# A change to a kernel

A Trainium2 kernel in Tile. Each change is traced through the code before it is run; then its result is given, and at the end why.

## The inputs

From the reference program:

~~~python
D_MODEL = 1024
BATCH = 1
SEQ = 512
DEPTH = 2
DEC_BATCH = 8
DEC_SEQ = 4
PAST_LEN = 1024
PAGE_SIZE = 128
WINDOW = 128
SWA_BLOCK = WINDOW
HD_A = 64
HQ_A = 8
HKV_A = 2
G_A = HQ_A // HKV_A
H_B = 4
DK_B = 64
DV_B = 128
GATE_RANK = 16
GATE_TAU = 16.0
GLA_CHUNK = 64
CONV_W = 3
D_FF = ((8 * D_MODEL // 3 + 127) // 128) * 128
N_EVEN = (DEPTH + 1) // 2
N_ODD = DEPTH // 2
EPS = 1e-6
SPLIT_EVEN = (HQ_A * HD_A, HKV_A * HD_A, HKV_A * HD_A, H_B * DK_B, H_B * DK_B, H_B * DV_B, H_B * DV_B, GATE_RANK)
D_IN_EVEN = sum(SPLIT_EVEN)
D_MIX_EVEN = HQ_A * HD_A + H_B * DV_B
kernel_name = "hybrid_swa_gla_shortconv_convffn_step"
_drawn_inputs = setup_inputs
def setup_inputs(seed: int = 0) -> dict:
    key = jax.random.key(seed)
    ks = jax.random.split(key, 24)
    f32 = jnp.float32
    D = D_MODEL
    F2 = 2 * D_FF
    def nrm(k, shape, scale):
        return jax.random.normal(k, shape, f32) * scale
    return {
        "x_prompt": nrm(ks[0], (BATCH, SEQ, D), 1.0),
        "x_sample": nrm(ks[1], (DEC_BATCH, DEC_SEQ, D), 1.0),
        "cache_swa_k": nrm(ks[2], (N_EVEN, DEC_BATCH, WINDOW, HKV_A, HD_A), 1.0),
        "cache_swa_v": nrm(ks[3], (N_EVEN, DEC_BATCH, WINDOW, HKV_A, HD_A), 1.0),
        "state_gla": nrm(ks[4], (N_EVEN, DEC_BATCH, H_B, DK_B, DV_B), 0.5),
        "state_conv": nrm(ks[5], (N_ODD, DEC_BATCH, CONV_W - 1, D), 1.0),
        "state_ffn": nrm(ks[6], (DEPTH, DEC_BATCH, CONV_W - 1, F2), 1.0),
        "norm_mix_pre": 1.0 + nrm(ks[7], (DEPTH, D), 0.05),
        "norm_mix_post": 1.0 + nrm(ks[8], (DEPTH, D), 0.05),
        "norm_ffn_pre": 1.0 + nrm(ks[9], (DEPTH, D), 0.05),
        "norm_ffn_post": 1.0 + nrm(ks[10], (DEPTH, D), 0.05),
        "w_in_even": nrm(ks[11], (N_EVEN, D, D_IN_EVEN), D ** -0.5),
        "w_gate_up": nrm(ks[12], (N_EVEN, GATE_RANK, H_B * DK_B), GATE_RANK ** -0.5),
        "b_gate": nrm(ks[13], (N_EVEN, H_B * DK_B), 0.1),
        "attn_sinks": nrm(ks[14], (N_EVEN, HQ_A), 0.5),
        "gla_norm": 1.0 + nrm(ks[15], (N_EVEN, H_B * DV_B), 0.05),
        "w_out_even": nrm(ks[16], (N_EVEN, D_MIX_EVEN, D), D_MIX_EVEN ** -0.5),
        "w_in_odd": nrm(ks[17], (N_ODD, D, 3 * D), D ** -0.5),
        "conv_w_odd": nrm(ks[18], (N_ODD, CONV_W, D), CONV_W ** -0.5),
        "w_out_odd": nrm(ks[19], (N_ODD, D, D), D ** -0.5),
        "ffn_up": nrm(ks[20], (DEPTH, D, F2), D ** -0.5),
        "ffn_conv_w": nrm(ks[21], (DEPTH, CONV_W, F2), CONV_W ** -0.5),
        "ffn_conv_b": nrm(ks[22], (DEPTH, F2), 0.02),
        "ffn_down": nrm(ks[23], (DEPTH, D_FF, D), D_FF ** -0.5),
    }
def setup_inputs(seed=0):
    import zlib
    import numpy as np
    out = dict(_drawn_inputs(seed))
    spreads = {}
    factors = {}
    for name, (base, spread) in spreads.items():
        noise = np.random.default_rng([zlib.crc32(name.encode()), seed]).standard_normal(out[name].shape)
        drawn = base * np.exp(spread * noise) if base else spread * noise
        out[name] = __import__('jax').numpy.asarray(drawn.astype(out[name].dtype))
    for name, factor in factors.items():
        out[name] = (out[name] * factor).astype(out[name].dtype)
    return out
~~~

## The kernel

This version passes the check below. Parts that the changes do not touch are left out, as marked.

~~~python
from contextlib import ExitStack
import numpy as np
import concourse.bacc as _bacc
import concourse.bass as bass
import concourse.tile as tile
from concourse import mybir
from concourse._compat import with_exitstack
from concourse.bass_utils import run_bass_kernel_spmd as _run
from concourse.masks import make_identity
F32 = mybir.dt.float32
F32R = mybir.dt.float32r
U32 = mybir.dt.uint32
AF = mybir.ActivationFunctionType
ALU = mybir.AluOpType
AX = mybir.AxisListType
P = 128
D = 1024
NC = D // P
TP = 512
NB, NT = 8, 4
TS = NB * NT
T = TP + TS
HALF = ((0, 256), (256, 288))
W = 128
HD = 64
F = 2816
FC = F // P
C2 = 2 * FC
PARTS = (4, 4, 4, 4, 2, 4)
RAW, PLAIN = 5, 6
UN = 4 * P
MID = T // 2
GLV = (64, 32, 16, 8, 4, 2, 1)
EPS = 1e-6
NEG = -1e30
AW = 568
SLOPES = [2.0 ** (-(i + 1)) for i in range(8)]
QA, KA, VA, QB, KB, VB, RB, GLR = 0, 512, 640, 768, 1024, 1280, 1792, 2304
def _constants():
    qi = np.arange(P)[:, None]
    sj = np.arange(2 * P)[None, :]
    dist = P + qi - sj
    ok = (dist >= 0) & (dist <= W)
    ndist = np.where(ok, -dist, 2.0 * NEG).astype(np.float32)
    rows = np.arange(P)
    n4, h, t = rows // 32, (rows // 4) % 8, rows % 4
    sl = np.array(SLOPES)[h]
    dbias = np.full((P, 2, P + TS), NEG, np.float32)
    for g in range(2):
        n = 4 * g + n4
        dc = W + t[:, None] - np.arange(P)[None, :]
        dbias[:, g, :P] = np.where(dc <= W, -sl[:, None] * dc, NEG)
        m = np.arange(TS)[None, :]
        dn = t[:, None] - (m % 4)
        dbias[:, g, P:] = np.where((m // 4 == n[:, None]) & (dn >= 0), -sl[:, None] * dn, NEG)
    hsel = (h[:, None] == np.arange(8)[None, :]).astype(np.float32)
    nsl = np.broadcast_to(-np.array(SLOPES)[None, :], (P, 8))
    j = np.arange(P)[:, None]
    i = np.arange(P)[None, :]
    tri = [(j <= i) / 16.0, (j > i) / 16.0]
    masks = []
    for hh in GLV:
        masks.append((j // (2 * hh) == i // (2 * hh)) & (j % (2 * hh) < hh) & (i % (2 * hh) >= hh))
    masks.append(j == i)
    blk = j // 4 == i // 4
    strii = [blk & (j <= i), blk & (j > i)]
    cat = np.concatenate(tri + masks, axis=1).astype(np.float32)
    small = np.concatenate([s[:, :32] / 16.0 for s in strii] + [(j // 4 == np.arange(8)[None, :])], axis=1)
    return (
        np.concatenate([ndist, dbias.reshape(P, -1), hsel, nsl], axis=1).astype(np.float32),
        np.concatenate([cat, small], axis=1).astype(np.float32),
    )
CA_N = 256 + 2 * (P + TS) + 16
CB_N = 10 * P + 32 * 2 + 8
@with_exitstack
def tile_hybrid_step(
    ctx,
    tc,
    x_prompt,
    x_sample,
    cache_k,
    cache_v,
    state_gla,
    state_conv,
    state_ffn,
    norm_mix_pre,
    norm_mix_post,
    norm_ffn_pre,
    norm_ffn_post,
    w_in_even,
    w_gate_up,
    b_gate,
    attn_sinks,
    gla_norm,
    w_out_even,
    w_in_odd,
    conv_w_odd,
    w_out_odd,
    ffn_up,
    ffn_conv_w,
    ffn_conv_b,
    ffn_down,
    const_a,
    const_b,
    y_prompt,
    y_sample,
    swa_k_p,
    swa_v_p,
    gla_p,
    conv_p,
    ffn_p,
    swa_k_s,
    swa_v_s,
    gla_s,
    conv_s,
    ffn_s,
):
    nc = tc.nc
    V, S, G, PE = nc.vector, nc.scalar, nc.gpsimd, nc.tensor
    cpool = ctx.enter_context(tc.tile_pool(name="cpool", bufs=1))
    apool = ctx.enter_context(tc.tile_pool(name="apool", bufs=48))
    wpool = ctx.enter_context(tc.tile_pool(name="wpool", bufs=10))
    kpool = ctx.enter_context(tc.tile_pool(name="kpool", bufs=2))
    hpool = ctx.enter_context(tc.tile_pool(name="hpool", bufs=6))
    vpool = ctx.enter_context(tc.tile_pool(name="vpool", bufs=8))
    pg = ctx.enter_context(tc.tile_pool(name="pg", bufs=5, space=bass.MemoryType.PSUM))
    px = ctx.enter_context(tc.tile_pool(name="px", bufs=3, space=bass.MemoryType.PSUM))
    uid = [0]
    def nm(s):
        uid[0] += 1
        return f"{s}{uid[0]}"
    def at(dt=F32, w=T, s="a"):
        return apool.tile([P, w], dt, tag="a", name=nm(s))
    def tt(w=T, s="t"):
        return apool.tile([P, w], F32, tag="t", name=nm(s), bufs=10)
    def sm_(w=256, s="m"):
        return hpool.tile([P, w], F32, tag="h", name=nm(s))
    def pst(s="ps"):
        return px.tile([P, 512], F32, tag="px", name=nm(s))
    def ht():
        return hpool.tile([P, 288], F32, tag="h", name=nm("h"))
    def vt_(n, s="v"):
        return vpool.tile([P, n], F32, tag="v", name=nm(s))
    def bc_mid(ap2, n):
        return ap2.unsqueeze(1).to_broadcast([ap2.shape[0], n, ap2.shape[1]])
    ident = cpool.tile([P, P], F32, tag="ident", name="ident")
    make_identity(nc, ident)
    ones = cpool.tile([P, 1], F32, tag="ones", name="ones")
    V.memset(ones, 1.0)
    warm = cpool.tile([P, 1], F32, tag="warm", name="warm")
    S.activation(warm, ones, AF.Square)
    mhalf = cpool.tile([P, 8], F32, tag="mhalf", name="mhalf")
    V.memset(mhalf, -0.5)
    def transpose(out, in_):
        k = in_.shape[0]
        PE.transpose(out, in_, ident[:k, :k])
    units = []
    wready = []
    hold = []
    vhold = []
    def raw_tile():
        return wpool.tile([P, UN], F32, tag="wr", name=nm("wr"), bufs=11)
    def prepare(upto, eng=V):
        while len(wready) <= min(upto, len(units) - 1):
            load = units[len(wready)]
            src = load()
            wl = wpool.tile([P, UN], F32R, tag="wl", name=nm("wl"))
            wh = wpool.tile([P, UN], F32R, tag="wh", name=nm("wh"))
            ins = S.activation(wh, src, AF.Copy)
            in_turn("hi", ins)
            if hold:
                behind(ins, hold[0])
            ins = eng.tensor_tensor(wl, src, wh.bitcast(F32), ALU.subtract)
            in_turn("lo" if eng is V else "lo_g", ins)
            if vhold and eng is V:
                behind(ins, vhold[0])
            if load in packed_units:
                wk, lk = (t.rearrange("p (k c) -> p k c", k=4) for t in (wh, wl))
                eng.tensor_copy(wk[:, :, 16:32], lk[:, :, 0:16])
            wready.append((wh, wl))
    packed_units = []
    turn = {}
    def in_turn(what, ins):
        if what in turn:
            behind(ins, turn[what])
        turn[what] = ins
    def unit(w, r0, c0, nkb=4):
        def load():
            wr = raw_tile()
            ins = nc.sync.dma_start(
                wr.rearrange("p (k c) -> p k c", k=nkb),
                w[r0 : r0 + nkb * P, c0 : c0 + UN // nkb].rearrange("(k p) c -> p k c", p=P),
            )
            in_turn("load", ins)
            return wr
        return load
    def cols(w, c0):
        return [unit(w, r0, c0) for r0 in (0, 4 * P)]
    def down(w, r0, nkb):
        if nkb == 8:
            return [u for m in range(NC) for u in cols(w, m * P)]
        step = 4 // nkb
        return [unit(w, r0, m * P, nkb) for m in range(0, NC, step)]
    def quads(w, c1, c2):
        t = {}
        def load(k, r0, c0):
            t[k] = unit(w, r0, c0)()
        def more(k, src):
            in_turn("sum", G.dma_start(t[k], src, accum_op=ALU.add))
        def rows(k, r0, c0):
            src = w[r0 : r0 + 4 * P, c0 : c0 + P].rearrange("(k p) c -> p k c", p=P)
            in_turn("sum", G.dma_start(t[k].rearrange("p (k c) -> p k c", k=4), src, accum_op=ALU.add))
        def first():
            load("a", 0, c1)
            load("s1", 0, c2)
            rows("s1", 4 * P, c2)
            load("s2", 0, c1)
            more("s2", t["s1"])
            load("b", 4 * P, c1)
            load("s3", 0, c1)
            rows("s3", 0, c2)
            load("s4", 4 * P, c1)
            more("s4", t["s2"])
            load("d", 4 * P, c2)
            return t["a"]
        return [first] + [lambda k=k: t[k] for k in ("s2", "s1", "b", "s3", "s4", "d")]
    nxt = [0]
    def mm3(ps, w, i, xh, xl, kb, n, sl, first, last, packed=False):
        wh, wl = w
        wh, wl = wh[:, i * P : i * P + P], wl[:, i * P : i * P + P]
        ins = PE.matmul(ps[:, :n], lhsT=wh, rhs=xh[kb][:, sl], start=first, stop=False, skip_group_check=True)
        for f in fences:
            f[0] -= 3 * n / 2400.0
            if f[0] < 0.0:
                behind(ins, f[1])
        PE.matmul(ps[:, :n], lhsT=wh, rhs=xl[kb][:, sl], start=False, stop=last and packed, skip_group_check=True)
        if not packed:
            PE.matmul(ps[:, :n], lhsT=wl, rhs=xh[kb][:, sl], start=False, stop=last, skip_group_check=True)
    fences = []
    def behind(ins, first):
        tc.add_manual_dep(
            ins.ins,
            first.ins.name,
            mybir.DependencyInfo(mybir.DependencyClass.NoSync, mybir.DependencyReason.DATA),
            reason="issue order",
        )
    def fence(ins, us):
        fences.append([us, ins])
    late = []
    def run(jobs, order, ahead=4, hook=None, tick=None, spare=()):
        base = nxt[0]
        nkb = jobs[0][0]
        per = 2 if nkb == 2 else 1
        nu = max(1, nkb // 4)
        nxt[0] += nu * len(jobs) // per
        def at_unit(j, kb):
            if per == 2:
                return base + j // 2, kb * 2 + j % 2
            return base + j * nu + kb // 4, kb % 4
        for grp in order:
            prepare(at_unit(max(j for j, _ in grp), nkb - 1)[0] + ahead)
            pss = []
            for j, hf in grp:
                pss.append(pst() if (j, hf) in spare else pg.tile([P, 512], F32, tag="pg", name=nm("pg")))
            for kb in range(nkb):
                if hook:
                    hook(kb)
                for (j, hf), ps in zip(grp, pss):
                    _, xh, xl, ev, *packed = jobs[j]
                    t0, n = HALF[hf]
                    u, i = at_unit(j, kb)
                    mm3(ps, wready[u], i, xh, xl, kb, n, slice(t0, t0 + n), kb == 0, kb == nkb - 1, *packed)
            while late and grp[0][1] == 1:
                late.pop(0)()
            for (j, hf), ps in zip(grp, pss):
                jobs[j][3](hf, ps)
            if tick:
                tick()
    def product(ps, xs, first, ahead=8):
        u = nxt[0]
        nxt[0] += 1
        prepare(u + ahead)
        xh, xl = zip(*xs)
        for kb in range(4):
            mm3(ps, wready[u], kb, xh, xl, kb, MID, slice(0, MID), first and kb == 0, kb == 3)
    def halves(n):
        return [[(j, hf)] for j in range(n) for hf in range(2)]
    def seq(n, j0=0):
        return [[(j, 0), (j, 1)] for j in range(j0, j0 + n)]
    def load_rows(parts):
        n = sum(r for _, r in parts)
        rows = tt(w=P, s="rows")
        k = 0
        for src, r in parts:
            nc.scalar.dma_start(rows[k : k + r, :], src)
            k += r
        return rows, n
    def to_cols(dst, rows, n):
        ps = pst()
        transpose(ps[:, :n], rows[:n, :])
        S.activation(dst, ps[:, :n], AF.Copy)
    def rstd_half(ss, bc, hf, lag=None):
        ps = pst()
        t0, n = HALF[hf]
        starts = (0, 128) if hf == 0 else (256, 384, T - P)
        k = len(starts)
        for i, s0 in enumerate(starts):
            ins = PE.matmul(ps[:, i : i + 1], lhsT=ss[:, s0 : s0 + P], rhs=ones, start=True, stop=True)
        if lag:
            fence(ins, lag[0])
        r = vt_(8, "r")
        V.tensor_scalar(r[:, :k], ps[:, :k], 1.0 / D, EPS, ALU.mult, ALU.add)
        G.tensor_tensor(r[:, :k], r[:, :k], mhalf[:, :k], ALU.pow)
        pb = ps[:, 16 : 16 + n]
        for i, s0 in enumerate(starts):
            lhs = r[:, i : i + 1].to_broadcast([P, P])
            if i == 2:
                ins = PE.matmul(pb[:, 256:288], lhsT=lhs, rhs=ident[:, 96:128], start=True, stop=True)
            else:
                ins = PE.matmul(pb[:, i * P : (i + 1) * P], lhsT=lhs, rhs=ident, start=True, stop=True)
        if lag:
            fence(ins, lag[1])
        S.activation(bc[:, t0 : t0 + n], pb, AF.Copy)
    xres = [cpool.tile([P, T], F32, tag=f"x{c}", name=f"xres{c}") for c in range(NC)]
    wi = w_in_even[0]
    def load_qa(c, r0):
        def load():
            wr = raw_tile()
            wv = wr.rearrange("p (k c) -> p k c", k=4)
            for kv in range(2):
                o = QA + 256 * kv + 64 * c
                nc.sync.dma_start(
                    wv[:, :, kv * 64 : kv * 64 + 64],
                    wi[r0 : r0 + 4 * P, o : o + 64].rearrange("(k p) c -> p k c", p=P),
                )
            return wr
        return load
    def load_glr(r0):
        def load():
            wr = raw_tile()
            G.memset(wr, 0.0)
            ins = nc.sync.dma_start(
                wr.rearrange("p (k c) -> p k c", k=4)[:, :, :16],
                wi[r0 : r0 + 4 * P, GLR : GLR + 16].rearrange("(k p) c -> p k c", p=P),
            )
            in_turn("load", ins)
            return wr
        packed_units.append(load)
        return load
    def load_out_even(m):
        def load():
            wr = raw_tile()
            for kv in range(2):
                nc.sync.dma_start(
                    wr.rearrange("p (k c) -> p k c", k=4)[kv * 64 : kv * 64 + 64, :, :],
                    w_out_even[0][256 * kv : 256 * kv + 256, m * P : m * P + P].rearrange("(c p) m -> p c m", p=64),
                )
            return wr
        return load
    units += cols(wi, KB)
    units += [load_glr(0), load_glr(4 * P)]
    for o in (KB + P, QB, QB + P, VB, VB + P, VB + 2 * P, VB + 3 * P, VA, KA):
# ... lines 363 to 369 left out
    def ffn_order():
        yield "raw", 0, RAW
        c0, done = 0, RAW
        for pi, n in enumerate(PARTS):
            upto = FC if pi >= len(PARTS) - 2 else max(RAW, c0 + n + 2) if pi else RAW
            for c in range(done, upto):
                yield "plain" if c < PLAIN else "pair", c, 1
            done = max(done, upto)
            yield "down", c0, n
            c0 += n
    def ffn_units(l):
        for kind, c, n in ffn_order():
            if kind == "down":
                units.extend(down(ffn_down[l], c * P, n))
            elif kind != "pair":
                for k in range(c, c + n):
                    units.extend(cols(ffn_up[l], k * P) + cols(ffn_up[l], F + k * P))
            else:
                units.extend(quads(ffn_up[l], c * P, F + c * P))
# ... lines 389 to 394 left out
    gv = cpool.tile([P, 92], F32, tag="gv", name="gv")
    xts = []
    def load_x(g):
        xt = []
        for hf in range(2):
            xt.append(wpool.tile([P, 2, 256], F32, tag="wh" if hf == 0 else "wl", name=nm("xt")))
            src = x_prompt[0].rearrange("(j p) d -> p j d", p=P)
            ins = nc.sync.dma_start(xt[hf], src[:, 2 * hf : 2 * hf + 2, g * 256 : g * 256 + 256])
            in_turn("load", ins)
        xts.append(xt)
    def load_unit(i):
        load, t = units[i], units[i]()
        units[i] = lambda: t
        if load in packed_units:
            packed_units.append(units[i])
# ... lines 410 to 423 left out
    def gcol(kind, l, c):
        k = kind * 16 + l * 8 + c
        return gv[:, k : k + 1]
    def new_x():
        return [at(F32R, s="xh") for _ in range(NC)], [at(F32R, s="xl") for _ in range(NC)]
    def split(h, lo, src, sl, g=None):
        if g is None:
            S.activation(h, src, AF.Copy)
            return V.tensor_tensor(lo, src, h.bitcast(F32), ALU.subtract)
        else:
            S.activation(h, src, AF.Copy, scale=g)
            V.scalar_tensor_tensor(lo, src, g, h.bitcast(F32), ALU.mult, ALU.subtract)
    def accum_sq(ss, src, c, sl, eng=None, after=None):
        if c == 0:
            S.activation(ss[:, sl], src, AF.Square)
        else:
            q = ht()
            n = sl.stop - sl.start
            S.activation(q[:, :n], src, AF.Square)
            eng = eng or (V if c == NC - 1 else G)
            ins = eng.tensor_tensor(ss[:, sl], ss[:, sl], q[:, :n], ALU.add)
            if after is not None:
                behind(ins, after)
            return ins
# ... lines 448 to 462 left out
    LAG_X = ((0.5, 2.0), (1.5, 3.0))
    xss = at(s="ss")
    def x_hook(kb):
        if kb == 0:
            x_chunk(0)
        for hf in range(2):
            t0, n = HALF[hf]
            accum_sq(xss, xres[kb][:, t0 : t0 + n], kb, slice(t0, t0 + n))
        if kb + 1 < NC:
            x_chunk(kb + 1)
# ... lines 473 to 485 left out
    LATER = 3
    EARLY = 5
    class Post:
        def __init__(self, kind, l, nxt_kind, nxt_l):
            self.kind, self.l, self.nk, self.nl = kind, l, nxt_kind, nxt_l
            self.m = [at(s="m") for _ in range(NC)]
            self.ss = self.bc = None
            self.cnt = [0, 0]
        def ev(self, m, first=True, last=True):
            def f(hf, ps):
                t0, n = HALF[hf]
                sl = slice(t0, t0 + n)
                if first:
                    self.out = S.activation(self.m[m][:, sl], ps[:, :n], AF.Copy)
                else:
                    V.tensor_tensor(self.m[m][:, sl], self.m[m][:, sl], ps[:, :n], ALU.add)
                if last:
                    src = ps[:, :n] if first else self.m[m][:, sl]
                    if self.ss is None:
                        self.ss, self.bc = at(s="pss"), at(s="pbc")
                    self.square(self.cnt[hf], src, hf, sl)
                    self.collect(m, hf, sl)
                    self.cnt[hf] += 1
                    if self.cnt[hf] == NC:
                        self.finish(hf)
            return f
        def square(self, m, src, hf, sl):
            self.total = accum_sq(self.ss, src, m, sl)
        def collect(self, m, hf, sl):
            pass
# ... lines 516 to 536 left out
            def chain(ins):
                if order:
                    behind(ins, order[-1])
                order.append(ins)
            def scaled(c):
                m = self.m[c][:, sl]
                chain(V.scalar_tensor_tensor(m, m, gcol(self.kind, self.l, c), self.bc[:, sl], ALU.mult, ALU.mult))
            def add(c):
                x = xres[c][:, sl]
                chain(V.tensor_tensor(x, x, self.m[c][:, sl], ALU.add))
                if self.nk is not None:
                    S.activation(self.xh[c][:, sl], x, AF.Copy, scale=gcol(self.nk, self.nl, c))
            def low(c):
                if self.nk is None:
                    return
                g, x = gcol(self.nk, self.nl, c), xres[c][:, sl]
                h, lo = self.xh[c][:, sl].bitcast(F32), self.xl[c][:, sl]
                if hf == 0 and c >= LATER:
                    self.later.append(lambda: V.scalar_tensor_tensor(lo, x, g, h, ALU.mult, ALU.subtract))
                else:
                    chain(V.scalar_tensor_tensor(lo, x, g, h, ALU.mult, ALU.subtract))
# ... lines 558 to 568 left out
        def next_norm(self, hf, cs, after=None):
            t0, n = HALF[hf]
            sl = slice(t0, t0 + n)
            for c in cs:
                accum_sq(self.nss, xres[c][:, sl], c, sl, V, after)
            if cs[-1] < NC - 1:
                return
            if hf == 0:
                rstd_half(self.nss, self.nbc, 0)
            else:
                late.append(lambda: rstd_half(self.nss, self.nbc, 1))
    class Final(Post):
        BLOCKS = (256, 384)
        def turn(self, pool, src, g, t0):
            ps = pool.tile([P, 512], F32, tag=pool.name, name=nm("pt"))
            for k in range(4):
                transpose(ps[:, k * P : k * P + P], src[4 * g + k][:, t0 : t0 + P])
            return ps
        def block(self, t, c):
            k = (c % 2) * P + (c // 2) * TS
            return t[:, k : k + TS]
        def turn_sample(self, pool, src):
            ps = pool.tile([P, 512], F32, tag=pool.name, name=nm("pt"))
            for k in (0, P):
                transpose(ps[:, k : k + P], src[:, k : k + P])
            return ps
        def begin(self):
            self.x = []
            for t0 in self.BLOCKS:
                x = at(w=512, s="xt")
                V.tensor_copy(x, self.turn(px, xres, 0, t0))
                self.x.append([x])
            xs, self.ms = tt(w=256, s="xs"), tt(w=256, s="ms")
            for c in range(NC):
                G.tensor_copy(self.block(xs, c), xres[c][:, TP:T])
            self.xs = at(w=256, s="xt")
            S.activation(self.xs, self.turn_sample(px, xs)[:, :256], AF.Copy)
        def square(self, m, src, hf, sl):
            if hf == 0 or m < NC - 2:
                accum_sq(self.ss, src, m, sl)
                return
            q = ht()
            self.sq = S.activation(q, src, AF.Square)
            self.total = V.tensor_tensor(self.ss[:, sl], self.ss[:, sl], q, ALU.add)
        def scaled_out(self, m):
            gain = gcol(self.kind, self.l, m)
            sl = slice(256, TP)
            V.tensor_scalar(self.block(self.ms, m), self.m[m][:, TP:T], gain, None, ALU.mult)
            ins = S.activation(self.m[m][:, sl], self.m[m][:, sl], AF.Copy, scale=gain)
            if m >= NC - 2:
                behind(ins, self.sq)
# ... lines 620 to 632 left out
        def out_first(self, g, after):
            for j in range(2):
                ps = self.turn(px, xres, g, j * P)
                o = tt(w=512, s="o")
                if after:
                    behind(V.tensor_copy(o, ps), after[j])
                else:
                    S.activation(o, ps, AF.Copy)
                (nc.sync if j == 0 else nc.scalar).dma_start(
                    y_prompt[0, j * P : j * P + P, g * 512 : g * 512 + 512], o
                )
        def finish(self, hf):
# ... lines 645 to 649 left out
            ps = pg.tile([P, 512], F32, tag="pg", name=nm("pt"))
# ... lines 651 to 675 left out
    def even_mixer(xh, xl, bc, post):
# ... lines 677 to 684 left out
        U, L = cb0[:, 0:P], cb0[:, P : 2 * P]
# ... lines 686 to 688 left out
        sink = cpool.tile([P, 8], F32, tag="sink", name="sink")
        nsink = cpool.tile([P, 8], F32, tag="nsink", name="nsink")
        srow = cpool.tile([P, 2], F32, tag="srow", name="srow")
# ... lines 692 to 710 left out
        def sl_(hf):
            t0, n = HALF[hf]
            return slice(t0, t0 + n), n
        def ev_to(get, scale=None, rows=P):
            def f(hf, ps):
                sl, n = sl_(hf)
                dst = get()
                if scale is None:
                    V.tensor_tensor(dst[:rows, sl], ps[:rows, :n], bc[:rows, sl], ALU.mult)
                else:
                    V.scalar_tensor_tensor(dst[:rows, sl], ps[:rows, :n], scale, bc[:rows, sl], ALU.mult, ALU.mult)
            return f
        raw = []
        def ev_raw(get, rows=P):
            def f(hf, ps):
                sl, n = sl_(hf)
                dst = get()[:rows, sl]
                hold[:] = [S.activation(dst, ps[:rows, :n], AF.Copy)]
                raw.append((hf, dst, bc[:rows, sl]))
            return f
        def ev_list(lst, i, scale=None):
            def get():
                if lst[i] is None:
                    lst[i] = at(s="ev")
                return lst[i]
            return ev_to(get, scale)
        def ev_rb(c):
            def f(hf, ps):
                sl, n = sl_(hf)
                if sr[c] is None:
                    sr[c] = at(s="sr")
                V.tensor_tensor(sr[c][:, sl], ps[:, :n], bc[:, sl], ALU.mult)
                S.activation(sr[c][:, sl], sr[c][:, sl], AF.Silu)
                S.activation(sr[c][:, sl], sr[c][:, sl], AF.Copy, scale=gv[:, 64 + c : 65 + c])
            return f
# ... lines 746 to 748 left out
        def split_oa(hf):
            sl, _ = sl_(hf)
            for c in range(4):
                hh, hl = ohl(c)
                split(hh[:, sl], hl[:, sl], oa[c][:, sl], None)
        def ohl(c):
            if oh[c] is None:
                oh[c], ol[c] = at(F32R, s="oh"), at(F32R, s="ol")
            return oh[c], ol[c]
# ... lines 758 to 788 left out
        def cumsums():
# ... lines 790 to 792 left out
            for hb in range(2):
# ... lines 794 to 807 left out
                e = cpool.tile([P, 12], F32, tag=f"eb{hb}", name=nm("eb"))
# ... lines 809 to 846 left out
        def halfs(t, h):
            return t.rearrange("p (n s h) -> p n s h", s=2, h=h)
        def level_exps(h, n):
            es = []
            for hb in range(2):
                e = tt(s="e")
                bv, ev = halfs(st["b"][hb][:, :n], h), halfs(e[:, :n], h)
                ref = bv[:, :, 0, h - 1 : h].to_broadcast([P, n // (2 * h), h])
                V.tensor_tensor(ev[:, :, 0, :], ref, bv[:, :, 0, :], ALU.subtract)
                V.tensor_tensor(ev[:, :, 1, :], bv[:, :, 1, :], ref, ALU.subtract)
                S.activation(e[:, :n], e[:, :n], AF.Exp)
                es.append(e)
            return es
# ... lines 860 to 917 left out
            def merge(dst, ps, mask, par, k):
                m = halfs(mask, h)[:, :, 1, :]
                V.copy_predicated(
                    dst.rearrange("p (k n s h) -> p k n s h", k=k, s=2, h=h)[:, :, :, 1, :],
                    m.unsqueeze(1).to_broadcast([m.shape[0], k, m.shape[1], h]).bitcast(U32),
                    ps.rearrange("p (k r n h) -> p k r n h", k=k, r=2, h=h)[:, :, par],
                )
# ... lines 925 to 985 left out
        def head_out(o, m, t0, pool=px):
            pt = pool.tile([P, 512], F32, tag=pool.name, name=nm("pt"))
# ... lines 988 to 1012 left out
        def gla_chunk(j):
# ... lines 1014 to 1039 left out
            pS = pg.tile([P, 512], F32, tag="pg", name=nm("pS"))
# ... lines 1041 to 1238 left out
            def p_t(kv):
                for hf in range(o0 // P, 2):
                    ps = pst()
                    for c in range(4):
                        transpose(ps[:, c * P : c * P + P], sv[kv * 4 + c][:, hf * P : hf * P + P])
                    pts[kv, hf] = tt(w=512, s="pt")
                    S.activation(pts[kv, hf], ps, AF.Copy)
# ... lines 1246 to 1262 left out
        def decode():
            KT = [tt(w=512, s="KT") for _ in range(2)]
# ... lines 1265 to 1284 left out
            K = P + TS
# ... lines 1286 to 1310 left out
            V.reciprocal(sm, sm)
            for g in range(2):
                V.tensor_scalar(s3[:, g, :], s3[:, g, :], sm[:, g : g + 1], None, ALU.mult)
            yield
            ps = pst()
            for g in range(2):
                transpose(ps[:, g * P : g * P + P], s3[:, g, 0:P])
                transpose(ps[:TS, 256 + g * P : 256 + g * P + P], s3[:, g, P:K])
            pt = tt(w=512, s="dpt")
            S.activation(pt[:, :256], ps[:, :256], AF.Copy)
            V.tensor_copy(pt[:TS, 256:], ps[:TS, 256:])
            yield
            po = pst()
            PE.matmul(po[:, :256], lhsT=st["nv"][:TS, 0:P], rhs=pt[:TS, 256:512], start=True, stop=False)
            for n in range(NB):
                PE.matmul(
                    po[:, n * 32 : n * 32 + 32],
                    lhsT=vc[n // 4][:, n % 4, :],
                    rhs=pt[:, n * 32 : n * 32 + 32],
                    start=False,
                    stop=n == NB - 1,
                )
            p5 = po[:, :256].rearrange("p (n k c t) -> p n k c t", n=NB, k=2, c=4)
            for c in range(4):
                for kv in range(2):
                    r = slice(64 * kv, 64 * kv + 64)
                    V.tensor_copy(oa[c][r, TP:T].rearrange("p (n t) -> p n t", t=4), p5[r, :, kv, c, :])
        kb[0] = at(s="ev")
        jobs = [(8, xh, xl, ev_raw(lambda: kb[0])), (8, xh, xl, ev_raw(lambda: glrT, rows=64), True)]
        jobs += [(8, xh, xl, ev_list(kb, 1))]
        jobs += [(8, xh, xl, ev_list(qb, i, 0.125)) for i in range(2)]
        jobs += [(8, xh, xl, ev_list(vb, c)) for c in range(4)]
        jobs += [(8, xh, xl, ev_to(lambda: va)), (8, xh, xl, ev_to(lambda: ka))]
        jobs += [(8, xh, xl, ev_list(qa, c)) for c in range(4)]
        jobs += [(8, xh, xl, ev_rb(c)) for c in range(4)]
        pos = [0]
        threads = []
        def tick():
            for g in list(threads):
                if next(g, 1) is not None:
                    threads.remove(g)
        pace = [1.0, 0.0]
        def paced():
            pace[1] += pace[0]
            while pace[1] >= 1.0 - 1e-6:
                pace[1] -= 1.0
                tick()
        def step(n, rate=1.0, hook=None):
            js = jobs[pos[0] : pos[0] + n]
            pos[0] += n
            pace[0] = rate
            if hook:
                run(js, [[(j, hf) for j in range(n) for hf in range(2)]], 4, hook)
            else:
                run(js, halves(n), 6, tick=paced)
        def drain():
            while threads:
                tick()
        def gla():
            st["on"] = []
            yield from vtoks()
            for j in range(4):
                gla_chunk(j)
                yield
            yield from gla_sample()
        ticks = [0]
        def attention():
            blocks = [attn_block(b) for b in range(4)]
            for b in range(5):
                for k in range(3):
                    if b < 4:
                        next(blocks[b])
                    if b > 0:
                        next(blocks[b - 1], 0)
                    ticks[0] += 1
                    yield
        step(2, hook=x_hook)
        for hf in range(2):
            rstd_half(xss, bc, hf, LAG_X[hf])
            for h, dst, b in raw:
                if h == hf:
                    G.tensor_tensor(dst, dst, b, ALU.mult)
        load_norms()
        even_consts()
        step(2)
        hold.clear()
        threads.append(gates())
        step(2)
        drain()
        threads.append(cumsums())
        step(2)
        drain()
        threads.append(levels())
        step(4, 2.0)
        drain()
        g = gla()
        threads.append(g)
        threads.append(kv_tok())
        step(4, 1.0)
        threads.append(attention())
        step(2, 1.0)
        heads = [0]
        def head(n):
            while heads[0] < min(n, len(st["on"])):
                for _ in head_out(*st["on"][heads[0]]):
                    pass
                heads[0] += 1
        started = [head_out(*st["on"][i], pg) for i in range(2)]
        for _ in range(3):
            for h in started:
                next(h)
        heads[0] = 2
        step(1, 1.0)
        for h in started:
            next(h)
        groups = [0]
        def second():
            paced()
            groups[0] += 1
            if groups[0] >= 2:
                head(5)
            if groups[0] == 8:
                while g in threads:
                    if next(g, 1) is not None:
                        threads.remove(g)
                head(5)
                pace[0] = 0.75
            if groups[0] == 4:
                threads.append(decode())
        pace[0] = 1.25
        run([(4, oh[4:], ol[4:], post.ev(m, True, False)) for m in range(8)], ALL8, tick=second)
        while ticks[0] < 9:
            tick()
        ffn_rows(0)
        split_oa(0)
        groups[0] = 0
        def third():
            paced()
            groups[0] += 1
            if groups[0] == 5:
                drain()
                split_oa(1)
        pace[0] = 1
        run([(4, oh[:4], ol[:4], post.ev(m, False, True)) for m in range(8)], ALL8, tick=third)
    early = {}
    def ffn_rows(l):
        cw = cpool.tile([P, 2, 2 * C2], F32, tag="cw", name=nm("cw"))
        wr = ffn_conv_w[l].rearrange("i (c p) -> (i c) p", p=P)
        br = ffn_conv_b[l : l + 1].rearrange("e (c p) -> (e c) p", p=P)
        for i, parts in enumerate(([(wr[0 : 2 * C2], 2 * C2)], [(wr[2 * C2 :], C2), (br, C2)])):
            to_cols(cw[:, i, :], *load_rows(parts))
        NR = NB * 2 * C2
        rows = [raw_tile().rearrange("p (j f) -> p j f", j=4) for _ in range(2)]
        src = state_ffn[l].rearrange("n i (c p) -> (n i c) p", p=P)
        nc.scalar.dma_start(rows[0], src[0 : 4 * P].rearrange("(j p) f -> p j f", p=P))
        nc.scalar.dma_start(rows[1][:, 0, :], src[4 * P : 5 * P])
        nc.scalar.dma_start(rows[1][: NR - 5 * P, 1, :], src[5 * P :])
        stT = kpool.tile([P, NR], F32, tag="k", name=nm("stT"))
        for g in range(2):
            ps = pst()
            n = 0
            for k in range(4 * g, min(6, 4 * g + 4)):
                m = min(P, NR - k * P)
                transpose(ps[:, n : n + m], rows[g][:m, k % 4, :])
                n += m
            S.activation(stT[:, g * 512 : g * 512 + n], ps[:, :n], AF.Copy)
        early["ffn", l] = (cw, stT)
    def odd_rows():
        stT = cpool.tile([P, NB * 2 * 8], F32, tag="scT", name="scT")
        to_cols(stT, *load_rows([(state_conv[0].rearrange("n i (c p) -> (n i c) p", p=P), P)]))
        early["odd"] = stT
    def ffn(l, xh, xl, bc, post):
        cw, stT = early["ffn", l]
        def cv(i, c):
            return cw[:, i // 2, (i % 2) * C2 + c : (i % 2) * C2 + c + 1]
        stv = stT.rearrange("p (n i c) -> p n i c", n=NB, i=2)
        uc = kpool.tile([P, 18 * C2], F32, tag="k", name=nm("uc"))
        ucv = uc.rearrange("p (g i c) -> p g i c", g=9, i=2)
        us = {}
        gs = {}
        ready = {}
        work = []
        put_off = []
        lagging = {RAW - 1, FC - 1} | {sum(PARTS[:i]) + 1 for i in range(2, len(PARTS) - 1)}
        def value(c):
            if c in lagging:
                put_off.append(lambda: conv(FC + c))
            else:
                conv(FC + c)
        def smp(t):
            return t[:, TP + 2 : TP + 2 + 6 * NB].rearrange("p (n k) -> p n k", k=6)
        def tv(t, t0=TP):
            return t[:, t0 : t0 + TS].rearrange("p (n t) -> p n t", t=NT)
        def convolve(c):
            if c < FC:
                conv(c)
            else:
                value(c - FC)
        def open_u(c):
            u = us[c] = tt(w=AW, s="u")
            G.memset(u[:, 0:2], 0.0)
            G.tensor_copy(smp(u)[:, :, 0:2], stv[:, :, :, c])
            return u
        def ev(c, scaled=True):
            def f(hf, ps):
                u = us[c] if c in us else open_u(c)
                if not scaled:
                    t0, n = HALF[hf]
                    S.activation(u[:, 2 + t0 : 258 + t0], ps[:, 0:256], AF.Copy)
                    if hf == 1:
                        S.activation(smp(u)[:, :, 2:6], tv(ps, 256), AF.Copy)
                        convolve(c)
                    return
                if hf == 0:
                    V.tensor_tensor(u[:, 2:258], ps[:, 0:256], bc[:, 0:256], ALU.mult)
                    return
                V.tensor_tensor(u[:, 258:514], ps[:, 0:256], bc[:, 256:512], ALU.mult)
                V.tensor_tensor(smp(u)[:, :, 2:6], tv(ps, 256), tv(bc), ALU.mult)
                convolve(c)
            return f
        def conv(c):
            u = us[c]
            G.tensor_copy(ucv[:, :, :, c], u[:, TP : TP + 54].rearrange("p (g k) -> p g k", k=6)[:, :, 0:2])
            y = tt(w=AW, s="y")
            S.activation(y[:, 0:560], u[:, 2:562], AF.Identity, scale=cv(2, c), bias=cv(3, c))
            V.scalar_tensor_tensor(y[:, 0:560], u[:, 1:561], cv(1, c), y[:, 0:560], ALU.mult, ALU.add)
            V.scalar_tensor_tensor(y[:, 0:560], u[:, 0:560], cv(0, c), y[:, 0:560], ALU.mult, ALU.add)
            if c < FC:
                S.activation(y[:, 0:560], y[:, 0:560], AF.Gelu_apprx_tanh)
            us[c] = y
            if c >= FC:
                ya, yb = us.pop(c - FC), us.pop(c)
                g, gl = at(F32R, s="gh"), at(F32R, s="gl")
                V.tensor_tensor(ya[:, 0:560], ya[:, 0:560], yb[:, 0:560], ALU.mult)
                split(g[:, 0:TP], gl[:, 0:TP], ya[:, 0:TP], None)
                ready[c - FC] = split(tv(g), tv(gl), smp(ya)[:, :, 0:4], None)
                gs[c - FC] = (g, gl)
        xq = {k: [None] * 4 for k in ("11", "21", "22", "t1", "t2", "t3", "t4")}
        lo_h, hi_h = slice(0, MID), slice(MID, T)
        qd = [None] * 6
        q4 = [None] * 2
        def normed(c):
            x = tt(s="xn")
            ins = V.scalar_tensor_tensor(x, xres[c], gcol(2, l, c), bc, ALU.mult, ALU.mult)
            behind(ins, ready[PARTS[0] - 1])
            behind(S.activation(xh[c], x, AF.Copy), post.out)
            V.tensor_tensor(xl[c], x, xh[c].bitcast(F32), ALU.subtract)
            return x
        def operand(name, k, h, lo, sl):
            xq[name][k] = (h[:, sl], lo[:, sl])
        def normal(k):
            xa, xb = normed(k), normed(k + 4)
            operand("11", k, xh[k], xl[k], lo_h)
            operand("t4", k, xh[k], xl[k], hi_h)
            operand("21", k, xh[k + 4], xl[k + 4], lo_h)
            operand("22", k, xh[k + 4], xl[k + 4], hi_h)
            qd[k] = at(s="qd")
            if k % 2 == 0:
                qd[4 + k // 2], q4[k // 2] = at(s="qd"), at(s="q4")
            r = (lo_h, hi_h)[k % 2]
            u, v = qd[k], qd[4 + k // 2]
            V.tensor_tensor(u[:, lo_h], xa[:, lo_h], xa[:, hi_h], ALU.subtract)
            V.tensor_tensor(u[:, hi_h], xb[:, hi_h], u[:, lo_h], ALU.add)
            V.tensor_tensor(v[:, r], xa[:, hi_h], xb[:, hi_h], ALU.subtract)
            V.tensor_tensor(q4[k // 2][:, r], u[:, hi_h], xb[:, lo_h], ALU.subtract)
        def parts(i):
            h, lo = at(F32R, s="qh"), at(F32R, s="ql")
            split(h, lo, qd[i], None)
            names = [("t1", i), ("t2", i)] if i < 4 else [("t3", 2 * i - 8), ("t3", 2 * i - 7)]
            for (name, k), sl in zip(names, (lo_h, hi_h)):
                operand(name, k, h, lo, sl)
        def last_operand(k):
            split(xh[k][:, hi_h], xl[k][:, hi_h], q4[k // 2][:, (lo_h, hi_h)[k % 2]], None)
        def bank():
            return pg.tile([P, 512], F32, tag="pg", name=nm("pg"))
        def pair(c):
            h = slice(0, MID)
            pa, pb, pc, pd = bank(), bank(), bank(), bank()
            p1, p5, u2, u3 = ht(), ht(), ht(), ht()
            ua, ub = open_u(c), open_u(FC + c)
            product(pa, xq["11"], True)
            S.activation(p1[:, h], pa[:, h], AF.Copy)
            product(pb, xq["t2"], True)
            V.tensor_tensor(u2[:, h], p1[:, h], pb[:, h], ALU.subtract)
            product(pc, xq["t1"], True)
            S.activation(p5[:, h], pc[:, h], AF.Copy)
            product(pa, xq["21"], False)
            S.activation(ua[:, 2 : 2 + MID], pa[:, h], AF.Copy)
            product(pb, xq["t3"], False)
            V.tensor_tensor(u3[:, h], pb[:, h], p1[:, h], ALU.subtract)
            product(pc, xq["22"], False)
            n = TP - MID
            V.tensor_tensor(ua[:, 2 + MID : 2 + TP], pc[:, :n], u2[:, :n], ALU.add)
            V.tensor_tensor(smp(ua)[:, :, 2:6], tv(pc, n), tv(u2, n), ALU.add)
            conv(c)
            product(pd, xq["t4"], True)
            V.tensor_tensor(ub[:, 2 + MID : 2 + TP], u3[:, :n], p5[:, :n], ALU.subtract)
            V.tensor_tensor(smp(ub)[:, :, 2:6], tv(u3, n), tv(p5, n), ALU.subtract)
            V.tensor_tensor(ub[:, 2 : 2 + MID], u3[:, h], pd[:, h], ALU.subtract)
            value(c)
        def tick():
            if work:
                work.pop(0)()
        for kind, c0, n in ffn_order():
            if kind == "raw":
                jobs = []
                for c in range(c0, c0 + n):
                    jobs += [(8, xh, xl, ev(c)), (8, xh, xl, ev(FC + c))]
                run(jobs, FIRST4 + seq(len(jobs) - 5, 5), spare=SPARE)
                work += [lambda k=k: normal(k) for k in range(3)]
                put_off.append(lambda: normal(3))
            elif kind == "plain":
                work += [lambda i=i: (parts(i), parts(i + 1), parts(i + 2)) for i in (0, 3)]
                run([(8, xh, xl, ev(c, False)) for c in (c0, FC + c0)], seq(2), tick=tick)
                for k in range(4):
                    last_operand(k)
            elif kind == "pair":
                pair(c0)
            else:
                last = c0 + n == FC
                gh = [gs[c][0] for c in range(c0, c0 + n)]
                gl = [gs[c][1] for c in range(c0, c0 + n)]
                if last:
                    out_states(uc, ffn_p[l, 0].rearrange("i (c p) -> (i c) p", p=P),
                               ffn_s[l].rearrange("n i (c p) -> (n i c) p", p=P), 2 * C2)
                    if isinstance(post, Final):
                        post.begin()
                    else:
                        odd_rows()
                if not work:
                    work.append(lambda: None)
                work += put_off
                put_off.clear()
                jobs = [(n, gh, gl, post.ev(m, c0 == 0, last)) for m in range(8)]
                run(jobs, ALL8 if last else seq(8), tick=tick)
    def out_states(uc, dst_p, dst_s, n0):
        total = 9 * n0
        spans = [(0, n0)] + [(r, min(r + P, total)) for r in range(n0, total, P)]
        for g in range(0, len(spans), 4):
            ps = pst()
            o = tt(w=512, s="so")
            for i, (r0, r1) in enumerate(spans[g : g + 4]):
                transpose(ps[: r1 - r0, i * P : i * P + P], uc[:, r0:r1])
            for i, (r0, r1) in enumerate(spans[g : g + 4]):
                c = slice(i * P, i * P + P)
                S.activation(o[: r1 - r0, c], ps[: r1 - r0, c], AF.Copy)
                if r0 == 0:
                    nc.scalar.dma_start(dst_p, o[:n0, c])
                else:
                    nc.scalar.dma_start(dst_s[r0 - n0 : r1 - n0], o[: r1 - r0, c])
    FIRST4 = [[(j, 0) for j in range(5)], [(j, 1) for j in range(3)]]
    FIRST4 += [[(j, 1)] for j in range(3, 5)]
    SPARE = [(j, 1) for j in range(1, 3)]
    def odd_mixer(xh, xl, bc, post):
        stT = early["odd"]
        stv = stT.rearrange("p (n i c) -> p n i c", n=NB, i=2)
        uc = cpool.tile([P, 18 * 8], F32, tag="ucc", name="ucc")
        ucv = uc.rearrange("p (g i c) -> p g i c", g=9, i=2)
        bc2 = at(s="bc2")
        S.activation(bc2[:, :256], bc[:, :256], AF.Square)
        late.append(lambda: S.activation(bc2[:, 256:], bc[:, 256:], AF.Square))
        zh = [None] * NC
        zl = [None] * NC
        tmp = {}
        def smp(t):
            return t[:, TP + 2 : TP + 2 + 6 * NB].rearrange("p (n k) -> p n k", k=6)
        def tv(t, t0=TP):
            return t[:, t0 : t0 + TS].rearrange("p (n t) -> p n t", t=NT)
        def wc(i, c):
            k = 68 + i * 8 + c
            return gv[:, k : k + 1]
        def ev(kind, c):
            def f(hf, ps):
                t0, n = HALF[hf]
                sl = slice(t0, t0 + n)
                if kind == 0:
                    if hf == 0:
                        tmp["s", c] = tt(s="s1")
                        u = tt(w=AW, s="cu")
                        G.memset(u[:, 0:2], 0.0)
                        G.tensor_copy(smp(u)[:, :, 0:2], stv[:, :, :, c])
                        tmp["u", c] = u
                    V.tensor_tensor(tmp["s", c][:, sl], ps[:, :n], bc2[:, sl], ALU.mult)
                    return
                u = tmp["u", c]
                if kind == 1:
                    s1 = tmp["s", c]
                    if hf == 0:
                        tmp["y", c] = tt(w=AW, s="y")
                        V.tensor_tensor(u[:, 2:258], ps[:, 0:256], s1[:, 0:256], ALU.mult)
                    else:
                        V.tensor_tensor(u[:, 258:514], ps[:, 0:256], s1[:, 256:512], ALU.mult)
                        V.tensor_tensor(smp(u)[:, :, 2:6], tv(ps, 256), tv(s1), ALU.mult)
                        G.tensor_copy(
                            ucv[:, :, :, c], u[:, TP : TP + 54].rearrange("p (g k) -> p g k", k=6)[:, :, 0:2]
                        )
                    y = tmp["y", c]
                    a, e = (0, 256) if hf == 0 else (256, 560)
                    S.activation(y[:, a:e], u[:, a + 2 : e + 2], AF.Copy, scale=wc(2, c))
                    for i in (1, 0):
                        V.scalar_tensor_tensor(y[:, a:e], u[:, a + i : e + i], wc(i, c), y[:, a:e], ALU.mult, ALU.add)
                    V.tensor_tensor(y[:, a : a + 256], y[:, a : a + 256], bc[:, a : a + 256], ALU.mult)
                    if hf == 1:
                        V.tensor_tensor(smp(y)[:, :, 0:4], smp(y)[:, :, 0:4], tv(bc), ALU.mult)
                    return
                y = tmp["y", c]
                if hf == 0:
                    zh[c], zl[c] = at(F32R, s="zh"), at(F32R, s="zl")
                    tmp["z", c] = tt(s="z")
                z = tmp["z", c]
                V.tensor_tensor(z[:, t0 : t0 + 256], ps[:, 0:256], y[:, t0 : t0 + 256], ALU.mult)
                if hf == 1:
                    V.tensor_tensor(tv(z), tv(ps, 256), smp(y)[:, :, 0:4], ALU.mult)
                split(zh[c][:, sl], zl[c][:, sl], z[:, sl], None)
            return f
        jobs = []
        for c in range(NC):
            jobs += [(8, xh, xl, ev(k, c)) for k in range(3)]
        run(jobs, FIRST4 + seq(24 - 5, 5), spare=SPARE)
        out_states(uc, conv_p[0, 0].rearrange("i (c p) -> (i c) p", p=P),
                   conv_s[0].rearrange("n i (c p) -> (n i c) p", p=P), 16)
        ffn_rows(1)
        run([(8, zh, zl, post.ev(m)) for m in range(8)], LAST8)
    p1 = Post(1, 0, 2, 0)
    even_mixer(xh, xl, bc, p1)
    p2 = Post(3, 0, 0, 1)
# ... lines 1737 to 1741 left out
_INS = (
# ... lines 1743 to 1767 left out
_OUTS = {
# ... lines 1769 to 1781 left out
def _build(arrays):
    nc = _bacc.Bacc("TRN2", target_bir_lowering=False, num_devices=1, dynamic_dma_scratch_size=4096)
    aps = []
    for name, a in arrays.items():
        aps.append(nc.dram_tensor(name, a.shape, mybir.dt.from_np(a.dtype), kind="ExternalInput").ap())
    for name, shape in _OUTS.items():
        aps.append(nc.dram_tensor(name, shape, F32, kind="ExternalOutput").ap())
    with tile.TileContext(nc, schedule_with_timeline_sim=True) as tc:
        tile_hybrid_step(tc, *aps)
    return nc
def kernel(**inputs):
    arrays = {n: np.ascontiguousarray(np.asarray(inputs[n])) for n in _INS}
    arrays["const_a"], arrays["const_b"] = _constants()
    nc = _build(arrays)
    r = _run(nc, [arrays], core_ids=[0])
    return tuple(r.results[0][n] for n in _OUTS)
~~~

## The check

Each version is built for the chip and then run in the instruction-level simulator with its race detector on. The run must end, and the outputs must be finite and agree with the reference within bounds. A version can fail by a data race, a semaphore race, a deadlock, NaN or inf, wrong values, a read of memory that it has not written, or a refusal by the build. The simulator fills memory that was never written with NaN and refuses most reads of bytes that still belong to an earlier tile. Tile gives a tile its slot at its first write; tiles of one tag take their slots in the order in which the code first writes them, while other ready work may be reordered; a deadlock over slots is found when the kernel is built.

## Change 1, to the kernel above

~~~diff
--- before.py
+++ after.py
@@ -118,7 +118,7 @@
     nc = tc.nc
     V, S, G, PE = nc.vector, nc.scalar, nc.gpsimd, nc.tensor
     cpool = ctx.enter_context(tc.tile_pool(name="cpool", bufs=1))
-    apool = ctx.enter_context(tc.tile_pool(name="apool", bufs=48))
+    apool = ctx.enter_context(tc.tile_pool(name="apool", bufs=40))
     wpool = ctx.enter_context(tc.tile_pool(name="wpool", bufs=10))
     kpool = ctx.enter_context(tc.tile_pool(name="kpool", bufs=2))
     hpool = ctx.enter_context(tc.tile_pool(name="hpool", bufs=6))
@@ -159,7 +159,7 @@
     hold = []
     vhold = []
     def raw_tile():
-        return wpool.tile([P, UN], F32, tag="wr", name=nm("wr"), bufs=11)
+        return wpool.tile([P, UN], F32, tag="wr", name=nm("wr"), bufs=18)
     def prepare(upto, eng=V):
         while len(wready) <= min(upto, len(units) - 1):
             load = units[len(wready)]
~~~

### Trace

1. The diff, hunk by hunk.
 - `apool` goes from `bufs=48` to `bufs=40`. This is the default of tag "a", the `at()` tiles, `[P, 544]` in 4-byte types. Tag "t" keeps its own `bufs=10`.
 - `raw_tile()` goes from `bufs=11` to `bufs=18`. This is tag "wr" of `wpool`, `[P, 512]` F32.
 - No instruction, shape, bank or wait is edited.

2. Does SBUF still hold everything? An "a" slot is 544·4 = 2176 bytes per partition, so eight fewer save 17408. A "wr" slot is 512·4 = 2048 bytes, so seven more cost 14336. The net is 3072 bytes less than a version that fits, so space gives no refusal.

3. Can 18 raw slots break the loads? Each weight load writes its own tile and `prepare` reads it. More slots only let loads start earlier, and Tile still orders the reuse of a slot. The `accum_op` DMAs in `quads` access tiles named in `t`, whose dependencies are tracked and which `in_turn("sum", ...)` also keeps in issue order. Nothing here shrinks, so the raw tag can lose no slot it had.

4. Are 40 "a" slots enough? The printed `ffn` allows a count. `ffn_order()` gives raw 0–4, down 0–3, plain 5, pairs 6–9, down 4–7, and so on. Layer 0 has `post = p2`, an ordinary `Post`.
 - `xh` and `xl`: 16 tiles. `normal(k)` for k = 0..3 puts them all in `xq["11"]`, `"21"`, `"22"`, `"t4"`, read by every `pair` through chunk 21.
 - `post.m`: 8 tiles, first written in down 0 (`c0 == 0`) and added to by each later down. They live past the last one.
 - `parts(0..5)`: `h, lo = at(F32R, s="qh"), at(F32R, s="ql")`, 12 tiles, read as t1, t2, t3 by every pair.
 Standing total from the first pair on: 36.

5. What must sit beside those 36? Down 4–7 uses `jobs = [(n, gh, gl, ...)]` with n = 4. Output m = 0 reads `gs` of chunks 4, 5, 6 and 7, and m = 7 reads chunk 4 again. Four pairs, 8 tiles, must coexist: 44. With the lookahead chunks 8 and 9 it is 48, exactly the old pool. So 40 is short by at least 4 here.

6. Could reordering release something in time? Follow the count from the end of down 0. `gs` 0–3 are dead and `xn` and `bc` are finished with after `normal(3)`. Live: 16 + 8 + `gs` 4 (2 tiles, made by the put-off `conv(FC + 4)`) + `qd` 6 + `q4` 2 = 34.
 - Plain, first tick: `parts(0..2)` add 2 each, and each releases one `qd` after its split: 37.
 - Second group: `value(5)` makes `gs` 5: 39.
 - Second tick, `parts(3)`: `qh` takes slot 40 and `ql` finds none. Is this final? `last_operand` stands later in the code, but needs no new "a" tile and may run early, after the plain matmuls. It frees both `q4` tiles. So this point can clear.

7. Go on with that most favourable schedule. Before `parts(4)`: 16 + 8 + `gs` 4 and 5 (4) + eight split tiles + `qd[4]`, `qd[5]` = 38. `parts(4)` reaches 40, then releases `qd[4]`: 39. `parts(5)` writes `qh` into slot 40. Its `ql` needs a 41st.

8. Who can release one?
 - `qd[5]` is read by the very subtraction that writes `ql`.
 - `gs` 4 and 5 are read by down 4–7, which also needs `gs` 6 and 7, later tiles of this tag.
 - `xh`, `xl` and the earlier split tiles are read by pair 6 onward. The t3 product of pair 6 needs `parts(5)`.
 - `post.m` waits for the last down.
 Every holder waits on the missing tile or something after it. Tiles of one tag are first written in code order, so nothing overtakes. The cycle is closed.

9. Left out partly or wholly: apply, finish, collect, the GLA and attention helpers. Any further "a" tile they hold could only tighten the count, or meet the shortage earlier.

10. Weighing: space fits, the raw tag is harmless, and no order between accesses is removed. The shortage in step 8 holds on every schedule and does not depend on data. The forecast is a slot deadlock on tag "a", found while the kernel is built, at the latest at the split operands of the first FFN.

Verdict before the run: it deadlocks (chance of passing: 2 in 100).

### Result

The version deadlocked.

~~~text
DeadlockException: Deadlock detected!
Tile ps228_1079 (needed by I-1080, InstMatmult from kernel.py::890) is waiting for a slot of tag 'px' of pool 'px' (bufs=3); all of that tag's slots are held by ps225_1061, ps226_1067, ps227_1073.
Tile A214_1040 (needed by I-1066, InstTensorTensor from kernel.py::898) is waiting for a slot of tag 'a' of pool 'apool' (bufs=40); all of that tag's slots are held by b177_846, b183_888, bc41_168, ca54_181, ca55_182, cb56_183, cb57_184, cb58_185, es197_946, es199_951, ev131_554, ev140_619, ev149_684, ev167_779, ev176_844, ev195_941, ev213_1038, ev64_194, qe180_856, qe186_898, xh25_152, xh26_153, xh27_154, xh28_155, xh29_156, xh30_157, xh31_158, xh32_159, xl33_160, xl34_161, xl35_162, xl36_163, xl37_164, xl38_165, xl39_166, xl40_167, xq219_1045, xq220_1046, xq221_1047, xq222_1048.
Tile xd271_1353 (needed by I-1354, InstTensorTensor from kernel.py::865) is waiting for a slot of tag 't' of pool 'apool' (bufs=10); all of that tag's slots are held by e267_1331, e268_1335, xd231_1093, xd232_1098, xd238_1151, xd239_1156, xd251_1223, xd252_1228, xd258_1281, xd259_1286.
Tile wh320_1661 (needed by I-1662, InstActivation from kernel.py::169) is waiting for a slot of tag 'wh' of pool 'wpool' (bufs=10); all of that tag's slots are held by wh208_1003, wh211_1010, wh242_1165, wh245_1172, wh262_1295, wh265_1302, wh282_1429, wh285_1436, wh301_1555, wh304_1561.
Tile wr562_3131 (needed by I-3133, InstDMACopy from kernel.py::1465) is waiting for a slot of tag 'wr' of pool 'wpool' (bufs=18); all of that tag's slots are held by wr318_1658, wr321_1664, wr340_1793, wr343_1799, wr357_1918, wr360_1924, wr377_2048, wr380_2054, wr401_2186, wr404_2192, wr431_2365, wr434_2371, wr476_2633, wr483_2686, wr504_2763, wr520_2849, wr533_2916, wr543_2959.
[cut]
~~~

## Why change 1 failed

Another version passed the same check. Against the failing version:

~~~diff
--- before.py
+++ after.py
@@ -118,7 +118,7 @@
     nc = tc.nc
     V, S, G, PE = nc.vector, nc.scalar, nc.gpsimd, nc.tensor
     cpool = ctx.enter_context(tc.tile_pool(name="cpool", bufs=1))
-    apool = ctx.enter_context(tc.tile_pool(name="apool", bufs=40))
+    apool = ctx.enter_context(tc.tile_pool(name="apool", bufs=44))
     wpool = ctx.enter_context(tc.tile_pool(name="wpool", bufs=10))
     kpool = ctx.enter_context(tc.tile_pool(name="kpool", bufs=2))
     hpool = ctx.enter_context(tc.tile_pool(name="hpool", bufs=6))
@@ -147,6 +147,8 @@
     make_identity(nc, ident)
     ones = cpool.tile([P, 1], F32, tag="ones", name="ones")
     V.memset(ones, 1.0)
+    zeros = cpool.tile([P, 2], F32, tag="zeros", name="zeros")
+    V.memset(zeros, 0.0)
     warm = cpool.tile([P, 1], F32, tag="warm", name="warm")
     S.activation(warm, ones, AF.Square)
     mhalf = cpool.tile([P, 8], F32, tag="mhalf", name="mhalf")
@@ -159,7 +161,7 @@
     hold = []
     vhold = []
     def raw_tile():
-        return wpool.tile([P, UN], F32, tag="wr", name=nm("wr"), bufs=18)
+        return wpool.tile([P, UN], F32, tag="wr", name=nm("wr"), bufs=14)
     def prepare(upto, eng=V):
         while len(wready) <= min(upto, len(units) - 1):
             load = units[len(wready)]
@@ -1508,8 +1510,8 @@
                 value(c - FC)
         def open_u(c):
             u = us[c] = tt(w=AW, s="u")
-            G.memset(u[:, 0:2], 0.0)
-            G.tensor_copy(smp(u)[:, :, 0:2], stv[:, :, :, c])
+            S.activation(u[:, 0:2], zeros, AF.Copy)
+            S.activation(smp(u)[:, :, 0:2], stv[:, :, :, c], AF.Copy)
             return u
         def ev(c, scaled=True):
             def f(hf, ps):
@@ -1530,9 +1532,9 @@
             return f
         def conv(c):
             u = us[c]
-            G.tensor_copy(ucv[:, :, :, c], u[:, TP : TP + 54].rearrange("p (g k) -> p g k", k=6)[:, :, 0:2])
             y = tt(w=AW, s="y")
             S.activation(y[:, 0:560], u[:, 2:562], AF.Identity, scale=cv(2, c), bias=cv(3, c))
+            S.activation(ucv[:, :, :, c], u[:, TP : TP + 54].rearrange("p (g k) -> p g k", k=6)[:, :, 0:2], AF.Copy)
             V.scalar_tensor_tensor(y[:, 0:560], u[:, 1:561], cv(1, c), y[:, 0:560], ALU.mult, ALU.add)
             V.scalar_tensor_tensor(y[:, 0:560], u[:, 0:560], cv(0, c), y[:, 0:560], ALU.mult, ALU.add)
             if c < FC:
~~~

The cause is `bufs=40` on `apool`, the slot count of tag "a". The message's list for that tag counts out to 40: sixteen `xh` and `xl`, eight `ev`, four `xq`, three `cb`, two each of `b`, `ca`, `es` and `qe`, and `bc41`. Tile `A214_1040`, needed by I-1066, finds no free slot.

This is in the even mixer, before the first FFN. The `xh` and `xl` tiles stay held because later jobs, such as `ev_list(qa, c)` and `ev_rb(c)`, still read them. The waits on "px", "t", "wh" and "wr" are likely consequences: evacuation and weight use stall behind I-1066. The full cycle is not printed, because the lines that write the tiles `A` and `xq` are left out (I-1066 is from line 898, inside the omitted lines 860 to 917) and the message is cut.

The rule comes from the settled facts of the check and the message: a tile gets its slot at first write, tiles of one tag in code order, and a tile waits while all of that tag's slots are held.

With 48 slots the kernel passed. The repair's `bufs=44` hunk removes the shortage by supplying slots, so it is a cure and not a silencing. The "wr" queue, raised to 18 by the change, is full too, but more raw slots free no "a" slot.

On a chip. The build stops while the instructions are being ordered, so no program exists and nothing reaches a chip.

The trace in hindsight. Steps 6 to 8 decided it, by following tag "a" to a 41st tile. Recounted: 17408 − 14336 = 3072; 16 + 8 + 12 = 36; 36 + 8 = 44; 34, 37, 39 and 41 also hold.

The stop came earlier than the place traced, at `A214_1040` in the even mixer, as step 9 allowed ("meet the shortage earlier"). The FFN shortage is therefore not run at 40 slots. The passing version has 44, the figure of step 5, so that shortage is absent there.

The result settles that the pool is too small on the even mixer too. The even mixer's own count rested on left-out lines, and the trace did not guess it.

To carry over. When a change lowers `bufs` of a shared tag, count the tiles that must be live together in each phase, long-lived operands such as `xh` and `xl` first, and check whether any holder can be released without the tile that is waiting.
